# A change to a kernel

A Trainium2 kernel in Tile. Each change is traced through the code before it is run; then its result is given, and at the end why.

## The inputs

From the reference program:

~~~python
D_MODEL = 1024
BATCH = 1
SEQ = 256
DEPTH = 2
HEAD_DIM = 64
A_HEADS = 8
A_KV = 2
B_HEADS = 8
B_KV = 2
C_HEADS = 16
D_FF = 2816
GRID_W = 64
Q_BLOCK = 128
WINDOW = 128
NA_KH = 8
NA_KW = 16
ROPE_THETA = 10000.0
EPS = 1e-6
EVEN_IN = (A_HEADS + 2 * A_KV + B_HEADS + 2 * B_KV) * HEAD_DIM
EVEN_OUT = (A_HEADS + B_HEADS) * HEAD_DIM
ODD_IN = 3 * C_HEADS * HEAD_DIM
ODD_OUT = C_HEADS * HEAD_DIM
NEG_INF = -1e30
DEPTH_2 = 1
N_ATTN_HEADS = 8
ATTN_HEAD_DIM = 64
ATTN_WIDTH = N_ATTN_HEADS * ATTN_HEAD_DIM
N_REC_HEADS = 4
REC_HEAD_DIM = 128
REC_WIDTH = N_REC_HEADS * REC_HEAD_DIM
D_MIX = ATTN_WIDTH + REC_WIDTH
IN_COLS = 3 * ATTN_WIDTH + N_ATTN_HEADS + 4 * REC_WIDTH
CONV_WIDTH = 3
FOX_BLOCK = 128
HGRN_CHUNK = 64
LN_EPS = 1e-5
RMS_EPS = 1e-6
DEEPNORM_ALPHA = (2.0 * DEPTH_2) ** 0.25
DEEPNORM_BETA = (8.0 * DEPTH_2) ** -0.25
_drawn_inputs = setup_inputs
def setup_inputs(seed=0):
    out = dict(first_inputs(seed))
    for name, value in second_inputs(seed + 1).items():
        if name != "x":
            out[name + "_2"] = value
    return out
def setup_inputs(seed=0):
    import zlib
    import numpy as np
    out = dict(_drawn_inputs(seed))
    spreads = {}
    factors = {'a_q_norm': 6.509,
     'a_k_norm': 7.196,
     'b_sink': 8.0,
     'c_rel_bias': 3.087,
     'fox_f_bias_2': 4.666,
     'fox_norm_g_2': 3.433,
     'hgrn_norm_g_2': 6.089,
     'ln_mix_b_2': 2.846,
     'conv_b_2': 8.0,
     'ln_ffn_b_2': 2.737}
    for name, (base, spread) in spreads.items():
        noise = np.random.default_rng([zlib.crc32(name.encode()), seed]).standard_normal(out[name].shape)
        drawn = base * np.exp(spread * noise) if base else spread * noise
        out[name] = __import__('jax').numpy.asarray(drawn.astype(out[name].dtype))
    for name, factor in factors.items():
        out[name] = (out[name] * factor).astype(out[name].dtype)
    return out
~~~

## The kernel

This version passes the check below. Parts that the changes do not touch are left out, as marked.

~~~python
import math
from contextlib import ExitStack, nullcontext
import numpy as np
import concourse.bass as bass
import concourse.tile as tile
from concourse import mybir
from concourse.masks import make_identity
F32 = mybir.dt.float32
F32R = mybir.dt.float32r
AF = mybir.ActivationFunctionType
ALU = mybir.AluOpType
AX = mybir.AxisListType
P = 128
T = 256
D = 1024
DFF = 2816
KD = D // P
KF = DFF // P
BLK = 1024
NSLOT = 23
LOOK = 6
NWB = 5
NRAW = 5
NC1 = 14
NC2 = 7
NDEF = 6
MF = 0
FB = 0
EP = 1
R1 = 1
R2 = 1
P0 = 5
P1 = 16
PM = 2
S1 = 5
B1 = 8
S2 = 5
B2 = 8
COLS = ["ffn1_norm0", "mix_norm0", "ffn2_norm0", "ffn1_norm1", "mix_norm1", "ffn2_norm1",
        "final_norm", "ln_emb_g", "ln_emb_b", "fox_g", "hgrn_g", "ln_mix_g", "ln_mix_b",
        "conv0", "conv1", "conv2", "convb"]
COLW = [8] * 9 + [4, 4, 8, 8] + [44] * 4
COLO = {n: int(sum(COLW[:i])) for i, n in enumerate(COLS)}
NCOL = int(sum(COLW))
def _cols(w, starts, width=P):
    return [w[:, s:s + width] for s in starts]
def _wt(w, c0):
    return w[:, c0:c0 + P].reshape(KD, P, P).transpose(1, 0, 2).reshape(1, P, BLK)
def _ws(w):
    n = w.shape[1]
    assert n == 512
    k = w.shape[0] // P
    return w.reshape(k // 2, 2, P, n).transpose(0, 2, 1, 3).reshape(k // 2, P, BLK)
def _wd(w):
    k, m = w.shape[0] // P, w.shape[1] // P
    t = w.reshape(k, P, m, P).transpose(2, 0, 1, 3).reshape(m * k // 8, 8, P, P)
    return t.transpose(0, 2, 1, 3).reshape(m * k // 8, P, BLK)
def _wo(w):
    h = w.shape[0] // 2
    return np.concatenate([_wd(w[:h]), _wd(w[h:])])
def _ffn_blocks(wg, wu, wd):
    out = []
    for i in range(KF):
        out += [_wt(wg, i * P), _wt(wu, i * P)]
    out.append(_wd(wd))
    return np.concatenate(out)
def stage_blocks(stage, a):
    if stage in ("ffn10", "ffn20", "ffn11", "ffn21"):
        n, l = stage[:4], int(stage[4])
        return _ffn_blocks(a[f"{n}_w_gate"][l], a[f"{n}_w_up"][l], a[f"{n}_w_down"][l])
    if stage == "mix0":
        w, wo = a["even_w_in"][0], a["even_w_out"][0]
        hs = [w[:, i * 64:(i + 1) * 64] for i in range(24)]
        qa, ka, va, qb, kb, vb = hs[:8], hs[8:10], hs[10:12], hs[12:20], hs[20:22], hs[22:24]
        cat = lambda l: np.concatenate(l, axis=1)
        wor = wo.reshape(2, 8, 64, D)[:, HORD].reshape(D, D)
        return np.concatenate([_ws(cat(ka + va + kb + vb)), _ws(cat([qa[i] for i in HORD])),
                               _ws(cat([qb[i] for i in HORD])), _wo(wor)])
    if stage == "mix1":
        w = a["odd_w_qkv"][0]
        out = [_ws(w[:, 2 * D:2 * D + 512]), _ws(w[:, 2 * D + 512:])]
        for t in range(KD):
            out += [_wt(w, t * P), _wt(w, D + t * P)]
        return np.concatenate(out + [_wo(a["odd_w_out"][0])])
    if stage == "mix2":
        w = a["w_in_2"][0]
        qa, ka, va, qr = 0, 512, 1024, 1544
        fr, ir, gr = 2056, 2568, 3080
        out = [_wt(w, qr + t * P) for t in range(4)]
        out += [_wt(w, ka + t * P) for t in range(2)]
        out += [_ws(w[:, fr:fr + 512]), _ws(w[:, ir:ir + 512])]
        out += [_wt(w, ka + t * P) for t in range(2, 4)]
        out += [_wt(w, qa + t * P) for t in range(4)]
        out += [_ws(w[:, va:va + 512]), _ws(w[:, gr:gr + 512])]
        wo = a["w_o_2"][0]
        return np.concatenate(out + [_wo(wo)])
    if stage == "ffn2":
        w, wd = a["w_up_2"][0], a["w_down_2"][0]
        out = []
        for i in range(KF):
            out += [_wt(w, i * P), _wt(w, DFF + i * P)]
        t = np.concatenate([wd[:, c:c + 256].reshape(KF, P, 256) for c in (512, 768)])
        t = t.reshape(KF // 2, 4, P, 256).transpose(0, 2, 1, 3).reshape(KF // 2, P, BLK)
        return np.concatenate(out + [_ws(wd[:, :512]), t])
    raise KeyError(stage)
HORD = [0, 4, 1, 5, 2, 6, 3, 7]
STAGE_NBLK = {"ffn10": 66, "ffn20": 66, "ffn11": 66, "ffn21": 66, "mix0": 20, "mix1": 32, "mix2": 36, "ffn2": 66}
def _rope_tables():
    f = np.float32
    def cs(pos, dim):
        inv = (f(10000.0) ** (-np.arange(0, dim, 2, dtype=f) / f(dim))).astype(f)
        ang = (pos.astype(f)[:, None] * inv[None, :]).astype(f)
        return np.cos(ang).astype(f), np.sin(ang).astype(f)
    pos = np.arange(T)
    cr, sr = cs(pos // 64, 32)
    cc, sc = cs(pos % 64, 32)
    c1, s1 = cs(pos, 64)
    ca = np.concatenate([cr, cr, cc, cc], 1)
    sa = np.concatenate([-sr, sr, -sc, sc], 1)
    cb = np.concatenate([c1, c1], 1)
    sb = np.concatenate([-s1, s1], 1)
    t = np.stack([ca, sa, cb, sb], 1).reshape(2, P, 4 * 64)
    return np.ascontiguousarray(t.transpose(1, 0, 2)).reshape(P, 512)
def _band_mask():
    q, k = np.arange(T)[:, None], np.arange(T)[None, :]
    m = np.where(np.abs(q - k) <= 128, 0.0, -1e30).astype(np.float32)
    return np.ascontiguousarray(m.reshape(2, P, T).transpose(1, 0, 2)).reshape(P, 512)
def mix0_inputs(a):
    sw = np.concatenate([np.arange(16, 32), np.arange(16), np.arange(48, 64), np.arange(32, 48)])
    g = [a["a_q_norm"][0], a["a_q_norm"][0][sw], a["a_k_norm"][0], a["a_k_norm"][0][sw]]
    g = np.concatenate(g + [a["b_sink"][0][HORD]])
    return {"m0tab": np.concatenate([_rope_tables(), _band_mask()], 1),
            "m0row": np.ascontiguousarray(np.broadcast_to(g, (P, g.size)))}
def col_inputs(a):
    c = lambda v: v.reshape(-1, P).T
    return np.ascontiguousarray(np.concatenate([
        c(a["ffn1_norm"][0]), c(a["mix_norm"][0]), c(a["ffn2_norm"][0]),
        c(a["ffn1_norm"][1]), c(a["mix_norm"][1]), c(a["ffn2_norm"][1]),
        c(a["final_norm"]), c(a["ln_emb_g_2"]), c(a["ln_emb_b_2"]),
        c(a["fox_norm_g_2"][0]), c(a["hgrn_norm_g_2"][0]),
        c(a["ln_mix_g_2"][0]), c(a["ln_mix_b_2"][0]),
        c(a["conv_w_2"][0, 0]), c(a["conv_w_2"][0, 1]), c(a["conv_w_2"][0, 2]),
        c(a["conv_b_2"][0])], axis=1))
def mix1_inputs(a):
    c, w = np.arange(64)[:, None], np.arange(64)[None, :]
    cs = np.clip(c - 8, 0, 48)
    m = np.where((w >= cs) & (w < cs + 16), 0.0, -1e30).astype(np.float32)
    mask = np.tile(m, (2, 4))
    q, k = np.arange(T)[:, None], np.arange(T)[None, :]
    ri = k // 64 - q // 64 + 7
    ci = np.clip(k % 64 - q % 64 + 15, 0, 30)
    b = a["c_rel_bias"][0][:, ri, ci].reshape(KD, 2, 2, P, T)
    return {"m1mask": mask, "m1bias": np.ascontiguousarray(b.transpose(0, 3, 1, 2, 4)).reshape(KD, P, BLK)}
LEVELS = [64, 32, 16, 8, 4, 2, 1]
# ... lines 155 to 170 left out
def ffn2_inputs(a):
    return {"f2g": np.ascontiguousarray(a["ln_ffn_g_2"].reshape(1, D)),
            "f2b": np.ascontiguousarray(a["ln_ffn_b_2"].reshape(1, D))}
def host_arrays(a, stages):
    w = np.concatenate([stage_blocks(s, a) for s in stages])
    x = a["x"].reshape(T, KD, P).transpose(2, 1, 0)
    return {"wst": w, "xT": np.ascontiguousarray(x), "cols": col_inputs(a), **mix0_inputs(a), **mix1_inputs(a),
            **mix2_inputs(a), **ffn2_inputs(a)}
class K:
    def __init__(self, tc, ctx, aps, stages):
        self.tc, self.nc, self.aps, self.ctx = tc, tc.nc, aps, ctx
        pool = lambda n, b, **k: ctx.enter_context(tc.tile_pool(name=n, bufs=b, **k))
# ... lines 183 to 193 left out
    def slot(self, name, dt=F32, shape=(P, BLK)):
        t = self.sp.tile([P, BLK], dt, tag="slot", name=name, bufs=NSLOT)
        return t
    def tmp(self, tag, n, bufs=2, dt=F32):
        if n == T:
            return self.tp.tile([P, T], dt, tag="c1", name=tag, bufs=NC1)
        if n == 2 * T:
            return self.tp.tile([P, 2 * T], dt, tag="c2", name=tag, bufs=NC2)
        return self.tp.tile([P, n], dt, tag=tag, name=tag, bufs=bufs)
    def mm_ps(self):
        return self.pp.tile([P, 512], F32, tag="mm", name="mm", bufs=4)
    def six_ps(self):
        self.n6 = (self.n6 + 1) % 6
        return self.sc_ps() if self.n6 >= 4 else self.mm_ps()
    def sc_ps(self):
        return self.pp.tile([P, 512], F32, tag="sc", name="sc", bufs=2)
    def aux_ps(self):
        return self.pp.tile([P, 512], F32, tag="tr", name="aux", bufs=2)
    def load_unit(self, parts=1):
        if self.next_unit >= self.nblk:
            return
        u = self.next_unit
        self.next_unit += 1
        r = self.wp.tile([P, BLK], F32, tag="raw", name="raw", bufs=NRAW)
        n = BLK // parts
        for c in range(0, BLK, n):
            self.nc.sync.dma_start(out=r[:, c:c + n], in_=self.aps["wst"][u][:, c:c + n])
        self.raw[u] = r
    def load_late(self, out, src):
        with self.tc.issue_after(self.first_norm.ins):
            self.nc.gpsimd.dma_start(out=out, in_=src)
    def on_pool(self, b):
        n = b - (self.nblk - STAGE_NBLK["ffn2"])
        return P0 <= n < P1 and n % PM == 0
    def prep(self, parts=1):
# ... lines 229 to 233 left out
        wh = self.wp.tile([P, BLK], F32R, tag="wh", name="wh", bufs=NWB)
        wl = self.wp.tile([P, BLK], F32R, tag="wl", name="wl", bufs=NWB)
# ... lines 236 to 243 left out
    def block(self):
        b = self.cur
        self.cur += 1
        while self.next_prep < min(self.nblk, b + LOOK):
            self.prep()
        return self.ready.pop(b)
    def mm3(self, ps, wh, wl, xh, xl, first, last):
        mm = self.nc.tensor.matmul
        mm(ps, wh, xh, start=first, stop=False)
        mm(ps, wh, xl, start=False, stop=False)
        mm(ps, wl, xh, start=False, stop=last)
    def proj_t(self, ps):
        wh, wl = self.block()
        for k in range(KD):
            s = slice(k * P, (k + 1) * P)
            self.mm3(ps, wh[:, s], wl[:, s], self.xh(k), self.xl(k), k == 0, k == KD - 1)
    def proj_n(self, ps, after=None):
# ... lines 261 to 272 left out
    def mm3n(self, ps, xh, xl, wh, wl, first, last):
        mm = self.nc.tensor.matmul
        mm(ps, xh, wh, start=first, stop=False)
        mm(ps, xh, wl, start=False, stop=False)
        mm(ps, xl, wh, start=False, stop=last)
    def xh(self, k):
        return self.xht[k // 4][:, (k % 4) * T:(k % 4 + 1) * T]
    def xl(self, k):
        return self.xlt[k // 4][:, (k % 4) * T:(k % 4 + 1) * T]
    def x(self, k):
        return self.xt[:, k * T:(k + 1) * T]
    def col(self, n, j):
        o = COLO[n] + j
        return self.cols[:, o:o + 1]
    def setup(self):
        nc = self.nc
        self.xt = self.cp.tile([P, KD * T], F32, name="xt")
        self.cols = self.cp.tile([P, NCOL], F32, name="cols")
# ... lines 291 to 300 left out
        for _ in range(NRAW - 1):
            self.load_unit()
        self.ident = self.cp.tile([P, P], F32, name="ident")
        make_identity(nc, self.ident)
        nident = self.cp.tile([P, P], F32, name="nident")
        nc.vector.tensor_scalar(out=nident, in0=self.ident, scalar1=-1.0, scalar2=None, op0=ALU.mult)
        self.eye = {1.0: self.ident, -1.0: nident}
        self.ones = self.cp.tile([P, P], F32, name="ones")
        nc.vector.memset(self.ones, 1.0)
        self.eps = self.cp.tile([P, 3], F32, name="eps")
# ... lines 311 to 313 left out
    def norm_begin(self):
        self.xht = [self.slot(f"xh{i}", F32R) for i in range(2)]
        self.xlt = [self.slot(f"xl{i}", F32R) for i in range(2)]
# ... lines 317 to 330 left out
    def stat_cols(self, maps):
        ps = self.aux_ps()
        n = len(maps)
        for tt in range(2):
            for i, a in enumerate(maps):
                self.nc.tensor.matmul(ps[:, tt * n + i:tt * n + i + 1], a[:, tt * P:(tt + 1) * P],
                                      self.ones[:, 0:1], start=True, stop=True)
        return ps[:, :2 * n]
    def rsqrt(self, ss, scale, out, eps=0, ln=True):
        nc = self.nc
        n = out.shape[1]
        y, u, t = [self.tmp(f"nw{i}", 16, 3)[:, :n] for i in range(3)]
        nc.scalar.activation(u, ss, AF.Identity, scale=scale, bias=self.eps[:, eps:eps + 1])
        nc.scalar.activation(y, u, AF.Ln)
        self.last_exp = nc.scalar.activation(y, y, AF.Exp, scale=-0.5)
        nc.gpsimd.tensor_tensor(out=t, in0=y, in1=y, op=ALU.mult)
        nc.gpsimd.tensor_tensor(out=t, in0=t, in1=u, op=ALU.mult)
        nc.gpsimd.tensor_scalar(out=t, in0=t, scalar1=-0.5, scalar2=1.5, op0=ALU.mult, op1=ALU.add)
        nc.gpsimd.tensor_tensor(out=out, in0=t, in1=y, op=ALU.mult)
        return out
    def bcast_in(self, cols, sign=(1.0,)):
        dg = self.tmp("dg", len(cols) * T)
        for i, c in enumerate(cols):
            for tt in range(2):
                o = i * T + tt * P
                self.nc.scalar.activation(dg[:, o:o + P], self.eye[sign[i]], AF.Copy, scale=c[:, tt:tt + 1])
        return dg
    def bcast_out(self, dg, name):
        n = dg.shape[1]
        ps = self.aux_ps()
        self.nc.tensor.matmul(ps[:, :n], self.ones, dg, start=True, stop=True)
        out = self.tmp(name, n)
        self.nc.scalar.activation(out, ps[:, :n], AF.Copy)
        return out
    def bcast(self, cols, name):
        return self.bcast_out(self.bcast_in(cols), name)
    def norm_end(self, bcast=True):
        ss = self.stat_cols([self.acc])
        self.rcol = self.rsqrt(ss, 1.0 / D, self.tmp("rc", 2, 2))
        if bcast:
            self.rb = self.bcast([self.rcol], "rb")
    def ln_exp_tables(self):
        with self.tc.issue_after(self.last_act.ins):
            self.nc.scalar.preload_act_table_set("natural_log_exp_and_others")
    def ffn(self, next_gain):
# ... lines 376 to 398 left out
        for j in range(KD):
# ... lines 400 to 412 left out
            else:
                self.trans_tile(j)
    def head_scores(self, qT, kT, sc):
        ps = self.sc_ps().rearrange("p (a b) -> p a b", a=2)
        for qt in range(2):
            self.nc.tensor.matmul(ps[:, qt], qT[:, qt * P:(qt + 1) * P], kT, start=True, stop=True)
        return ps
    def head_exp(self, src, nm, den):
        nc = self.nc
        p = self.tmp("p", 2 * T).rearrange("p (a b) -> p a b", a=2)
        for qt in range(2):
            nc.scalar.activation(p[:, qt], src[:, qt], AF.Exp, bias=nm[:, qt:qt + 1],
                                 accum_out=den[:, qt:qt + 1])
        return p
    def head_norm(self, p, den):
        nc = self.nc
        rd = self.tmp("rd", 2, 3)
        nc.vector.reciprocal(rd, den)
        for qt in range(2):
            nc.vector.tensor_scalar(out=p[:, qt], in0=p[:, qt], scalar1=rd[:, qt:qt + 1],
                                    scalar2=None, op0=ALU.mult)
    def head_T(self, p):
        nc = self.nc
        ps = self.aux_ps().rearrange("p (a b) -> p a b", a=2)
        for qt in range(2):
            for kt in range(2):
                nc.tensor.transpose(ps[:, kt, qt * P:(qt + 1) * P], p[:, qt, kt * P:(kt + 1) * P], self.ident)
        pT = self.tmp("pT", 2 * T).rearrange("p (a b) -> p a b", a=2)
        nc.scalar.activation(pT, ps, AF.Copy)
        return pT
    def head_pv(self, po, pT, v, half):
        for kt in range(2):
            self.nc.tensor.matmul(po[half * 64:half * 64 + 64, :T], v[kt], pT[:, kt],
                                  start=kt == 0, stop=kt == 1)
    def split_tile(self, dh, dl, src):
        self.nc.scalar.activation(dh, src, AF.Copy)
        self.nc.vector.tensor_tensor(out=dl, in0=src, in1=dh.bitcast(F32), op=ALU.subtract)
# ... lines 450 to 471 left out
    def mix0(self, next_gain):
# ... lines 473 to 475 left out
        row = self.ap_.tile([P, 264], F32, tag="m0row", name="m0row", bufs=1)
# ... lines 477 to 486 left out
        CS = lambda n, tt: gq[:, n, tt]
        sink = row[:, 256:264]
        nsink = self.tmp("nsink", 8, 1)
        nc.vector.tensor_scalar(out=nsink, in0=sink, scalar1=-1.0, scalar2=None, op0=ALU.mult)
        def proj(dst, after=None):
            ps = [self.mm_ps() for _ in range(2)]
            for _ in self.proj_n(ps, after):
                pass
            for tt in range(2):
                nc.scalar.activation(dst[:, tt], ps[tt], AF.Copy, scale=self.rcol[:, tt:tt + 1])
        def rms(src, h, tagn):
            ss = self.tmp("ss" + tagn, 2 * h, 1)
            for tt in range(2):
                sq = self.tmp("w2", 512, 2)[:, :h * 64]
                nc.gpsimd.tensor_tensor(out=sq, in0=src[:, tt], in1=src[:, tt], op=ALU.mult)
                nc.vector.tensor_reduce(out=ss[:, tt * h:(tt + 1) * h],
                                        in_=sq.rearrange("p (h d) -> p h d", d=64), axis=AX.X, op=ALU.add)
            rr = self.rsqrt(ss, 1.0 / 64, self.tmp("rr" + tagn, 2 * h, 1))
            for tt in range(2):
                v = src[:, tt].rearrange("p (h d) -> p h d", d=64)
                nc.vector.tensor_tensor(out=v, in0=v, op=ALU.mult,
                                        in1=rr[:, tt * h:(tt + 1) * h].unsqueeze(2).to_broadcast([P, h, 64]))
        def rot(src, dst, h, n, sub):
            for tt in range(2):
                C, S = gq[:, n, tt, 0], gq[:, n, tt, 1]
# ... lines 512 to 519 left out
                SS = S.rearrange("p (g s d) -> p g s d", g=g, s=2).unsqueeze(1).to_broadcast([P, h, g, 2, sub // 2])
# ... lines 521 to 523 left out
                nc.vector.tensor_tensor(out=dst[:, tt], in0=dst[:, tt], in1=t, op=ALU.add)
        def tr(src, c0, dst, scale):
            ps = self.aux_ps().rearrange("p (a b) -> p a b", a=2)
            for tt in range(2):
                nc.tensor.transpose(ps[:, 0, tt * P:(tt + 1) * P], src[:, tt, c0:c0 + P], self.ident)
            nc.scalar.activation(dst, ps[:, 0], AF.Copy, scale=scale)
# ... lines 530 to 533 left out
        kT = self.slot("kT").rearrange("p (n c) -> p n c", n=4)
        qT = [self.slot(f"qT{i}").rearrange("p (n c) -> p n c", n=4) for i in range(2)]
        proj(kv, lambda: self.norm_end(False))
        ka, kb = kv[:, :, 0:128], kv[:, :, 256:384]
# ... lines 538 to 551 left out
        OH = lambda t: oh[t // 4][:, (t % 4) * T:(t % 4 + 1) * T]
        OL = lambda t: ol[t // 4][:, (t % 4) * T:(t % 4 + 1) * T]
        def soft_a(i, ps):
            nm, den = self.tmp("nm", 2, 3), self.tmp("den", 2, 3)
            nc.vector.tensor_reduce(out=nm, in_=ps, axis=AX.X, op=ALU.max, negate=True)
            p = self.head_exp(ps, nm, den)
            self.head_norm(p, den)
            return p
# ... lines 560 to 575 left out
        def head(b, t, half):
            r = slice(64 * half, 64 * half + 64)
            c = 128 + 256 * b + 64 * half
            return lambda: (qT[b][r, t], kT[r, b], [kv[:, kt, c:c + 64] for kt in range(2)], 4 * b + t, half)
        hs = [head(0, t, half) for t in range(4) for half in range(2)]
        for i, _ in enumerate(self.attention(hs, soft_a, OH, OL)):
# ... lines 582 to 587 left out
        for _ in self.out_half(OH, OL, 1, next_gain):
            pass
    def mix1(self, next_gain):
        nc = self.nc
        mask = self.ap_.tile([P, T], F32, tag="m1m", name="m1m", bufs=1)
        self.load_late(mask, self.aps["m1mask"])
        bias = {}
        def load_bias(t):
            b = self.slot("m1b")
            nc.gpsimd.dma_start(out=b, in_=self.aps["m1bias"][t])
            b3 = b.rearrange("p (n k) -> p n k", n=4)
            nc.gpsimd.tensor_tensor(out=b3, in0=b3, in1=mask.unsqueeze(1).to_broadcast([P, 4, T]), op=ALU.add)
            bias[t] = b3
# ... lines 601 to 612 left out
        OH = lambda t: oh[t // 4][:, (t % 4) * T:(t % 4 + 1) * T]
        OL = lambda t: ol[t // 4][:, (t % 4) * T:(t % 4 + 1) * T]
        qk = {}
        def qkproj():
            for t in range(KD):
                q, k = self.tmp("qT", T, 2), self.tmp("kT", T, 2)
                pq = self.mm_ps()[:, :T]
                yield from self.proj_t_steps(pq)
                nc.vector.scalar_tensor_tensor(out=q, in0=pq, scalar=0.125, in1=self.rb,
                                               op0=ALU.mult, op1=ALU.mult)
                pk = self.mm_ps()[:, :T]
                yield from self.proj_t_steps(pk)
                nc.vector.tensor_tensor(out=k, in0=pk, in1=self.rb, op=ALU.mult)
                qk[t] = (q, k)
# ... lines 627 to 642 left out
        def head(t, half):
            r = slice(64 * half, 64 * half + 64)
            c = (2 * t + half) % 8 * 64
            return lambda: (qk[t][0][r], qk[t][1][r], [v[t // 4][:, kt, c:c + 64] for kt in range(2)], t, half)
        main = qkproj()
        for _ in range(4):
# ... lines 649 to 651 left out
        self.interleave(main, att, stop_main=True)
        self.interleave(self.out_half(OH, OL, 0, None), att)
        self.norm_begin()
        for _ in self.out_half(OH, OL, 1, next_gain):
            pass
    def ln_begin(self):
        self.lacc = None
    def ln_tile(self, z, w):
        nc = self.nc
        if self.lacc is None:
            self.lacc = z, w
            return
        acc = self.tmp("lacc", 2 * T, 2)
        for i, v in enumerate((z, w)):
            nc.gpsimd.tensor_tensor(out=acc[:, i * T:i * T + T], in0=v, in1=self.lacc[i], op=ALU.add)
        self.lacc = acc[:, :T], acc[:, T:]
    def ln_end(self, eps, g, b, ndef, SPOS, BPOS):
# ... lines 669 to 671 left out
        with self.tc.manual_schedule(engines={mybir.EngineType.PE}):
# ... lines 673 to 682 left out
            A = self.rsqrt(q, 1.0, self.tmp("lA", 2, 2), eps)
# ... lines 684 to 700 left out
    def ln_apply(self, g, b, tiles):
        nc = self.nc
        for j in tiles:
            x = self.x(j)
            e = nc.gpsimd if j % 2 else nc.vector
            e.tensor_tensor(out=x, in0=self.mb, in1=x, op=ALU.subtract)
            e.tensor_tensor(out=x, in0=x, in1=self.nAb, op=ALU.mult)
            nc.scalar.activation(x, x, AF.Identity, scale=self.col(g, j), bias=self.col(b, j))
            nc.scalar.activation(self.xh(j), x, AF.Copy)
            nc.vector.tensor_tensor(out=self.xl(j), in0=x, in1=self.xh(j).bitcast(F32), op=ALU.subtract)
# ... lines 711 to 723 left out
    def def_tile(self, j, gain):
        nc = self.nc
        o = (j % 3) * 258
        h, l = self.dh[j // 3][:, o:o + T], self.dl[j // 3][:, o:o + T]
        nc.scalar.activation(h, self.x(j), AF.Copy, scale=gain)
        nc.vector.scalar_tensor_tensor(out=l, in0=self.x(j), scalar=gain, in1=h.bitcast(F32),
                                       op0=ALU.mult, op1=ALU.subtract)
    def def_proj(self, i):
        ps = self.six_ps()
        self.dps[i] = ps
        wh, wl = self.block()
        for k in range(KD):
            s = slice(k * P, (k + 1) * P)
            o = (k % 3) * 258
            self.mm3(ps[:, :258], wh[:, s], wl[:, s], self.dh[k // 3][:, o:o + 258],
                     self.dl[k // 3][:, o:o + 258], k == 0, k == KD - 1)
            if k % 2 == 1:
                yield i if k == KD - 1 else None
    def def_out(self, i):
        nc = self.nc
        ps = self.dps.pop(i)
        wb = self.tmp("wgb", 2, 4)
        nc.vector.tensor_copy(wb, ps[:, 256:258])
        v = self.tmp("dv", T)
        nc.vector.scalar_tensor_tensor(out=v, in0=self.mb, scalar=wb[:, 0:1], in1=ps[:, :T],
                                       op0=ALU.mult, op1=ALU.subtract)
        nc.gpsimd.tensor_tensor(out=v, in0=v, in1=self.nAb, op=ALU.mult)
        return v, wb[:, 1:2]
    def trans_tile(self, j):
        nc = self.nc
        if j == 0:
# ... lines 755 to 758 left out
            nc.vector.tensor_tensor(out=self.g2, in0=g, in1=g, op=ALU.mult)
            nc.vector.tensor_scalar(out=self.g2, in0=self.g2, scalar1=1e-5, scalar2=None, op0=ALU.add)
            nc.vector.tensor_tensor(out=self.gg, in0=g, op=ALU.mult,
                                    in1=self.cols[:, COLO["ln_emb_g"]:COLO["ln_emb_g"] + KD])
# ... lines 763 to 769 left out
    def trans(self):
        return self.ln_end(2, "ln_emb_g", "ln_emb_b", 6, S1, B1)
    def mix2(self, first):
        nc = self.nc
        ALPHA = 2.0 ** 0.25
        fa = self.ap_.tile([P, 64], F32, tag="m2fa", name="m2fa", bufs=1)
        self.load_late(fa, self.aps["m2fa"])
        fb = self.ap_.tile([P, 1], F32, tag="m2fb", name="m2fb", bufs=1)
        self.load_late(fb[:8], self.aps["m2fb"])
        tri = self.ap_.tile([P, P], F32, tag="m2tri", name="m2tri", bufs=1)
        self.load_late(tri, self.aps["m2tri"])
        msk = self.ap_.tile([P, BLK], mybir.dt.uint8, tag="m2msk", name="m2msk", bufs=1)
# ... lines 782 to 786 left out
        for tt in range(2):
            pf = self.slot("patf")
            nc.gpsimd.dma_start(out=pf, in_=self.aps["m2pat"][tt])
            pat.append((pf, self.slot("patr", F32R)))
        qrT = self.slot("qrT").rearrange("p (h t) -> p h t", h=4)
        for t in range(4):
            v, b = first[t]
            self.last_act = nc.scalar.activation(qrT[:, t], v, AF.Silu, bias=b)
        fq, fk = [self.slot(n).rearrange("p (h t) -> p h t", h=4) for n in ("fq", "fk")]
        for t in range(2):
            v, b = first[4 + t]
            nc.scalar.activation(fk[:, t], v, AF.Identity, bias=b)
        self.ln_exp_tables()
        with self.tc.issue_after(self.last_act.ins):
            for pf, pr in pat:
                nc.scalar.activation(pr, pf, AF.Copy)
        pat = [pr for _, pr in pat]
        ps = self.aux_ps()
        for k in range(KD):
            nc.tensor.matmul(ps[:8, :T], fa[:, k * 8:(k + 1) * 8], self.x(k), start=k == 0, stop=k == KD - 1)
        nf, na, ng = [self.tmp(n, T, 1)[:8] for n in ("s", "sg", "hp")]
        nc.vector.tensor_scalar(out=nf, in0=ps[:8, :T], scalar1=fb[:8], scalar2=-1.0, op0=ALU.add, op1=ALU.mult)
        nc.vector.scalar_tensor_tensor(out=na, in0=nf, scalar=-1.0, in1=nf, op0=ALU.mult, op1=ALU.min)
        nc.scalar.activation(na, na, AF.Exp)
        nc.scalar.activation(na, na, AF.Ln, bias=1.0)
        nc.vector.scalar_tensor_tensor(out=ng, in0=nf, scalar=0.0, in1=na, op0=ALU.max, op1=ALU.add)
        ncs = self.tmp("t", T, 2)[:8]
        on8 = self.tmp("on8", T, 1)[:8]
        nc.vector.memset(on8, 1.0)
        nc.vector.tensor_tensor_scan(out=ncs, data0=on8, data1=ng, initial=0.0, op0=ALU.mult, op1=ALU.add)
        scr = self.dp.tile([8, T], F32, name="scr")
        nc.gpsimd.dma_start(out=scr, in_=ncs)
        nat = lambda n, dt=F32: self.slot(n, dt).rearrange("p (t c) -> p t c", t=2)
        pf = [self.mm_ps() for _ in range(2)]
        for _ in self.proj_n(pf):
            pass
        f, lf, kr = nat("f"), nat("lf"), nat("kr")
        for tt in range(2):
# ... lines 825 to 835 left out
        for tt in range(2):
            self.split_tile(lh[:, tt], ll[:, tt], lf[:, tt])
        def projn(dst, fn=AF.Copy):
            ps = [self.mm_ps() for _ in range(2)]
            yield from self.proj_n(ps)
            for tt in range(2):
                nc.scalar.activation(dst[:, tt], ps[tt], fn)
        vr = nat("vr")
        for _ in projn(vr):
            pass
        kT = self.slot("kTr").rearrange("p (h t) -> p h t", h=4)
        for h in range(4):
            ps = self.aux_ps()
            for tt in range(2):
                nc.tensor.transpose(ps[:, tt * P:(tt + 1) * P], kr[:, tt, h * P:(h + 1) * P], self.ident)
            nc.scalar.activation(kT[:, h], ps[:, :T], AF.Copy)
        mixn = [self.slot(f"mix{tt}") for tt in range(2)]
        ssr = self.tmp("ssr", 8, 1)
        va = nat("va")
        sg = nat("sgr")
        def main():
            for dst, t, sc in [(fk, 2, 1.0), (fk, 3, 1.0)] + [(fq, t, 0.125) for t in range(4)]:
                ps = self.mm_ps()[:, :T]
                yield from self.proj_t_steps(ps)
                nc.scalar.activation(dst[:, t], ps, AF.Copy, scale=sc)
            yield from projn(va)
        def hgrn():
            for h in range(4):
                E = [self.slot(f"E{tt}").rearrange("p (l t) -> p l t", l=8) for tt in range(2)]
                for tt in range(2):
                    for hf in range(2):
                        ps = self.mm_ps()
                        c = slice(hf * 512, (hf + 1) * 512)
                        hs = slice(h * P, (h + 1) * P)
                        nc.tensor.matmul(ps, lh[:, tt, hs], pat[tt][:, c], start=True, stop=False)
                        nc.tensor.matmul(ps, ll[:, tt, hs], pat[tt][:, c], start=False, stop=True)
                        nc.scalar.activation(E[tt][:, hf * 4:hf * 4 + 4], ps.rearrange("p (l t) -> p l t", l=4), AF.Exp)
                    yield
                k3 = kT[:, h].rearrange("p (t c) -> p t c", t=2)
                q3 = qrT[:, h].rearrange("p (t c) -> p t c", t=2)
                nc.vector.tensor_tensor(out=E[0][:, 7], in0=E[0][:, 7], in1=k3[:, 0], op=ALU.mult)
                nc.vector.tensor_tensor(out=E[1][:, 7], in0=E[1][:, 7], in1=q3[:, 1], op=ALU.mult)
                for l, B in enumerate(LEVELS):
                    for o, src in ((0, k3), (1, q3)):
                        for tt in range(2):
                            v = E[tt][:, l].rearrange("p (n s b) -> p n s b", s=2, b=B)[:, :, o]
                            s = src[:, tt].rearrange("p (n s b) -> p n s b", s=2, b=B)[:, :, o]
                            e = nc.gpsimd if (l * 4 + o * 2 + tt) % 8 < EP else nc.vector
                            e.tensor_tensor(out=v, in0=v, in1=s, op=ALU.mult)
                yield
                A = self.ap_.tile([P, 3, P], F32, tag="A", name="A", bufs=2)
                nc.gpsimd.memset(A, 0.0)
                for l2 in range(4):
                    ps = self.sc_ps().rearrange("p (a b) -> p a b", a=2)
                    for li in range(2):
                        l = 2 * l2 + li
                        for tt in range(2):
                            a, b = (E[tt][:, l], E[tt][:, l]) if l < 7 else (k3[:, tt], q3[:, tt])
                            nc.tensor.matmul(ps[:, li, tt * P:(tt + 1) * P], a, b, start=True, stop=True)
                        nc.vector.copy_predicated(A[:, 0:2], msk[:, l].unsqueeze(1).to_broadcast([P, 2, P]),
                                                  ps[:, li].rearrange("p (t c) -> p t c", t=2))
                    yield
                ps = self.aux_ps()
                nc.tensor.matmul(ps[:, :P], E[0][:, 7], E[1][:, 7], start=True, stop=True)
                nc.scalar.activation(A[:, 2], ps[:, :P], AF.Copy)
                yield
                ps = self.aux_ps()
                hs = slice(h * P, (h + 1) * P)
                nc.tensor.matmul(ps[:, 0:P], A[:, 0], vr[:, 0, hs], start=True, stop=True)
                nc.tensor.matmul(ps[:, P:2 * P], A[:, 2], vr[:, 0, hs], start=True, stop=False)
                nc.tensor.matmul(ps[:, P:2 * P], A[:, 1], vr[:, 1, hs], start=False, stop=True)
                for tt in range(2):
                    o = mixn[tt][:, 512 + h * P:512 + (h + 1) * P]
                    nc.vector.tensor_copy(o, ps[:, tt * P:(tt + 1) * P])
                    jk = self.tmp("jk", P, 2)
                    nc.scalar.activation(jk, ps[:, tt * P:(tt + 1) * P], AF.Square,
                                         accum_out=ssr[:, tt * 4 + h:tt * 4 + h + 1])
                yield
        def mixT(dst, src, gain):
            ps = self.aux_ps()
            for tt in range(2):
                nc.tensor.transpose(ps[:, tt * P:(tt + 1) * P], mixn[tt][:, src * P:(src + 1) * P], self.ident)
            nc.scalar.activation(OH(dst), ps[:, :T], AF.Copy, scale=gain)
            nc.vector.scalar_tensor_tensor(out=OL(dst), in0=ps[:, :T], scalar=gain, in1=OH(dst).bitcast(F32),
                                           op0=ALU.mult, op1=ALU.subtract)
        def hgrn_end(rr):
            for h in range(4):
                for tt in range(2):
                    o = mixn[tt][:, 512 + h * P:512 + (h + 1) * P]
                    nc.vector.scalar_tensor_tensor(out=o, in0=o, scalar=rr[:, tt * 4 + h:tt * 4 + h + 1],
                                                   in1=sg[:, tt, h * P:(h + 1) * P], op0=ALU.mult, op1=ALU.mult)
            for t in range(4):
                mixT(4 + t, 4 + t, self.col("hgrn_g", t))
        kd = self.slot("kd").rearrange("p (h k) -> p h k", h=8)
        kb = [self.slot(f"kb{g}").rearrange("p (h k) -> p h k", h=4) for g in range(2)]
        def fox_bias():
            for g in range(2):
                h = slice(4 * g, 4 * g + 4)
                nc.gpsimd.dma_start(out=kb[g], in_=scr[h, :].partition_broadcast(P))
                t = tri.unsqueeze(1).to_broadcast([P, 4, P])
                nc.gpsimd.tensor_tensor(out=kd[:, h], in0=kb[g][:, :, :P], in1=t, op=ALU.add)
                nc.gpsimd.tensor_tensor(out=kb[g][:, :, P:], in0=kb[g][:, :, P:], in1=t, op=ALU.add)
        den = self.tmp("fden", 16, 1)
        def fox():
            n = 8
            st = {}
            for i in range(n + 3):
                if i < n:
                    r = slice(64 * (i % 2), 64 * (i % 2) + 64)
                    q, k = fq[r, i // 2], fk[r, i // 2]
                    ps = self.sc_ps().rearrange("p (a b) -> p a b", a=2)
                    nc.tensor.matmul(ps[:, 0, :P], q[:, :P], k[:, :P], start=True, stop=True)
                    nc.tensor.matmul(ps[:, 1], q[:, P:], k, start=True, stop=True)
                    nm = self.tmp("nm", 2, 3)
                    mx = self.tmp("mx", 2, 3)
                    for qt, b in enumerate((kd[:, i], kb[i // 4][:, i % 4])):
                        w = b.shape[1]
                        nc.vector.tensor_tensor_reduce(out=ps[:, qt, :w], in0=ps[:, qt, :w], in1=b,
                                                       scale=1.0, scalar=-3e38, op0=ALU.add, op1=ALU.max,
                                                       accum_out=mx[:, qt:qt + 1])
                    nc.vector.tensor_scalar(out=nm, in0=mx, scalar1=-1.0, scalar2=None, op0=ALU.mult)
                    p = self.tmp("p", 2 * T).rearrange("p (a b) -> p a b", a=2)
                    for qt, w in enumerate((P, T)):
# ... lines 959 to 961 left out
                    st[i] = [p, None]
                yield
                j = i - 2
                if 0 <= j < n:
# ... lines 966 to 973 left out
                if 0 <= j < n:
                    p, pT = st.pop(j)
                    if j % 4 == 0:
                        po = self.mm_ps().rearrange("p (t h d) -> p t h d", t=2, h=4)
                    c = slice(j * 64, (j + 1) * 64)
                    nc.tensor.matmul(po[:, 0, j % 4], pT[:, :P], va[:, 0, c], start=True, stop=True)
                    nc.tensor.matmul(po[:, 1, j % 4], pT[:, P:2 * P], va[:, 0, c], start=True, stop=False)
                    nc.tensor.matmul(po[:, 1, j % 4], pT[:, 2 * P:], va[:, 1, c], start=False, stop=True)
                    if j % 4 == 3:
                        g = j // 4
# ... lines 984 to 987 left out
                        for tt in range(2):
# ... lines 989 to 993 left out
                            nc.gpsimd.tensor_tensor(out=sq, in0=o, in1=o, op=ALU.mult)
                            nc.vector.tensor_reduce(out=ss[:, tt * 4:tt * 4 + 4], axis=AX.X, op=ALU.add,
                                                    in_=sq.rearrange("p (h d) -> p h d", h=4))
                        rr = self.rsqrt(ss, 1.0 / 64, self.tmp("frr", 8, 2))
                        for tt in range(2):
                            o3 = mixn[tt][:, g * 256:g * 256 + 256].rearrange("p (h d) -> p h d", h=4)
                            nc.vector.tensor_tensor(out=o3, in0=o3, op=ALU.mult,
                                                    in1=rr[:, tt * 4:tt * 4 + 4].unsqueeze(2).to_broadcast([P, 4, 64]))
                        for t in range(2):
                            mixT(2 * g + t, 2 * g + t, self.col("fox_g", 2 * g + t))
                yield
        oh = [self.slot(f"oh{i}", F32R) for i in range(2)]
        ol = [self.slot(f"ol{i}", F32R) for i in range(2)]
        OH = lambda t: oh[t // 4][:, (t % 4) * T:(t % 4 + 1) * T]
        OL = lambda t: ol[t // 4][:, (t % 4) * T:(t % 4 + 1) * T]
        side = hgrn()
        PEs = lambda f: self.tc.manual_schedule(engines={mybir.EngineType.PE}) if f else nullcontext()
        with PEs(MF & 1):
            if FB == 0:
                fox_bias()
            self.interleave(main(), side, stop_main=True, ratio=R1)
        if FB == 1:
            fox_bias()
        with PEs(MF & 2):
            self.interleave(fox(), side, ratio=R2)
        for _ in projn(sg):
            pass
        rr = self.rsqrt(ssr, 1.0 / P, self.tmp("rrr", 8, 1))
        with self.tc.issue_after(self.last_exp.ins):
            for tt in range(2):
                self.last_act = nc.scalar.activation(sg[:, tt], sg[:, tt], AF.Silu)
        self.ln_exp_tables()
        hgrn_end(rr)
        for _ in self.out_half(OH, OL, 0, None, ALPHA, six=True):
            pass
        self.ln_begin()
        self.def_begin("ln_mix_g", "ln_mix_b")
        for _ in self.out_half(OH, OL, 1, None, None, True):
            pass
        return self.ln_end(1, "ln_mix_g", "ln_mix_b", NDEF, S2, B2)
    def ffn2(self, first):
        nc = self.nc
        hh = [self.slot(f"hh{i}", F32R) for i in range(6)]
        hl = [self.slot(f"hl{i}", F32R) for i in range(6)]
        h = lambda t, k: t[k // 4][:, (k % 4) * T:(k % 4 + 1) * T]
        x2 = [self.slot(f"x2n{i}") for i in range(2)]
        for i in range(KF):
            y = []
            for u in range(2):
                c = u * KF + i
                t = self.tmp("s" if u == 0 else "sg", T)
                if 2 * i + u < len(first):
                    ps, b = first[2 * i + u]
                    nc.scalar.activation(ps, ps, AF.Identity, bias=b)
                else:
                    ps = self.six_ps()[:, :T]
                    self.proj_t(ps)
                nc.scalar.activation(t, ps, AF.Identity, scale=self.col("conv2", c), bias=self.col("convb", c))
                nc.vector.scalar_tensor_tensor(out=t[:, 1:], in0=ps[:, :T - 1], scalar=self.col("conv1", c),
                                               in1=t[:, 1:], op0=ALU.mult, op1=ALU.add)
                nc.vector.scalar_tensor_tensor(out=t[:, 2:], in0=ps[:, :T - 2], scalar=self.col("conv0", c),
                                               in1=t[:, 2:], op0=ALU.mult, op1=ALU.add)
                y.append(t)
            self.last_act = nc.scalar.activation(y[0], y[0], AF.Gelu)
            hp = self.tmp("hp", T)
# ... lines 1059 to 1074 left out
        for gi, (c0, cw) in enumerate(((0, 512), (512, 256), (768, 256))):
            ps = [self.mm_ps()[:, :cw] for _ in range(2)]
            held = []
            for k in range(KF):
# ... lines 1079 to 1082 left out
                w = wh[:, o:o + cw], wl[:, o:o + cw]
                late = gi == 2 and k >= KF - 16
                if late:
                    held.append((k, w))
                for tt in range(1 if late else 2):
                    self.down(ps[tt], h, hh, hl, k, tt, w)
            for tt in range(2):
# ... lines 1090 to 1092 left out
                x = x2[tt][:, c0:c0 + cw]
                nc.vector.tensor_tensor(out=x, in0=ps[tt], in1=x, op=ALU.add)
                nc.vector.bn_stats(out=st[:, tt, gi], in_=x)
                if gi == 2:
                    self.ffn2_out(tt, x2[tt], st[:, tt], gb)
    def ffn2_out(self, tt, x2, st, gb):
# ... lines 1099 to 1107 left out
        for i, c in enumerate(cs):
            x = x2[:, c]
            if i == 2:
                nc.scalar.activation(x, x, AF.Copy, scale=rr)
                nc.gpsimd.tensor_tensor(out=x, in0=x, in1=gb[1][:, c], op=ALU.add)
            else:
                nc.vector.scalar_tensor_tensor(out=x, in0=x, scalar=rr, in1=gb[1][:, c],
                                               op0=ALU.mult, op1=ALU.add)
            if i % 2:
                c = slice(c.stop - 512, c.stop)
                nc.sync.dma_start(out=self.aps["out"][0, tt * P:(tt + 1) * P, c], in_=x2[:, c])
    def down(self, ps, h, hh, hl, k, tt, w):
        s = slice(tt * P, (tt + 1) * P)
        self.mm3n(ps, h(hh, k)[:, s], h(hl, k)[:, s], *w, k == 0, k == KF - 1)
    def proj_t_steps(self, ps):
        wh, wl = self.block()
        for k in range(KD):
            s = slice(k * P, (k + 1) * P)
            self.mm3(ps, wh[:, s], wl[:, s], self.xh(k), self.xl(k), k == 0, k == KD - 1)
            if k % 4 == 3:
                yield
    def out_half(self, oh, ol, half, gain, alpha=None, ln=False, six=False):
        nc = self.nc
        n = 0
        for j in range(KD):
            ps = (self.six_ps() if six else self.mm_ps())[:, :T]
            for k in range(4):
                if n % 8 == 0:
# ... lines 1136 to 1139 left out
                if k % 2 == 1:
                    yield
            x = self.x(j)
            if alpha is not None:
# ... lines 1144 to 1148 left out
            if ln:
# ... lines 1150 to 1152 left out
                self.def_tile(j, self.col("ln_mix_g", j))
    def interleave(self, main, side, stop_main=False, ratio=1):
        live = [main] + [side] * ratio
        while live:
            for g in list(live):
                if g not in live:
                    continue
                try:
                    next(g)
                except StopIteration:
                    live = [o for o in live if o is not g]
                    if g is main and stop_main:
                        return
# ... lines 1166 to 1180 left out
STAGES = ["ffn10", "mix0", "ffn20", "ffn11", "mix1", "ffn21", "mix2", "ffn2"]
def kernel(**inputs):
# ... lines 1183 to 1188 left out
    for n, v in arrays.items():
        aps[n] = nc.dram_tensor(n, v.shape, mybir.dt.from_np(v.dtype), kind="ExternalInput").ap()
    aps["out"] = nc.dram_tensor("out", (1, T, D), F32, kind="ExternalOutput").ap()
# ... lines 1192 to 1197 left out
~~~

## The check

Each version is built for the chip and then run in the instruction-level simulator with its race detector on. The run must end, and the outputs must be finite and agree with the reference within bounds. A version can fail by a data race, a semaphore race, a deadlock, NaN or inf, wrong values, a read of memory that it has not written, or a refusal by the build. The simulator fills memory that was never written with NaN and refuses most reads of bytes that still belong to an earlier tile. Tile gives a tile its slot at its first write; tiles of one tag take their slots in the order in which the code first writes them, while other ready work may be reordered; a deadlock over slots is found when the kernel is built.

## Change 1, to the kernel above

~~~diff
--- before.py
+++ after.py
@@ -24,11 +24,16 @@
 NC1 = 14
 NC2 = 7
 NDEF = 6
-MF = 0
-FB = 0
+ORD = ["q0", "va", "q1", "k2", "q2", "k3", "q3", "sg"]
+HSC = 0
+FSC = 0
+WM = 10
+WA = 10
+WB = 10
+WF = 10
+SB = 0
+SF = 4
 EP = 1
-R1 = 1
-R2 = 1
 P0 = 5
 P1 = 16
 PM = 2
@@ -89,9 +94,12 @@
         out = [_wt(w, qr + t * P) for t in range(4)]
         out += [_wt(w, ka + t * P) for t in range(2)]
         out += [_ws(w[:, fr:fr + 512]), _ws(w[:, ir:ir + 512])]
-        out += [_wt(w, ka + t * P) for t in range(2, 4)]
-        out += [_wt(w, qa + t * P) for t in range(4)]
-        out += [_ws(w[:, va:va + 512]), _ws(w[:, gr:gr + 512])]
+        for d in ORD:
+            if len(d) == 2 and d[1].isdigit():
+                out.append(_wt(w, (qa if d[0] == "q" else ka) + int(d[1]) * P))
+            else:
+                c = {"va": va, "sg": gr}[d]
+                out.append(_ws(w[:, c:c + 512]))
         wo = a["w_o_2"][0]
         return np.concatenate(out + [_wo(wo)])
     if stage == "ffn2":
@@ -854,14 +862,23 @@
         va = nat("va")
         sg = nat("sgr")
         def main():
-            for dst, t, sc in [(fk, 2, 1.0), (fk, 3, 1.0)] + [(fq, t, 0.125) for t in range(4)]:
+            for d in ORD:
+                if d == "va":
+                    yield from projn(va)
+                    continue
+                if d == "sg":
+                    yield from projn(sg)
+                    continue
+                dst, t, sc = (fq if d[0] == "q" else fk), int(d[1]), (0.125 if d[0] == "q" else 1.0)
                 ps = self.mm_ps()[:, :T]
                 yield from self.proj_t_steps(ps)
                 nc.scalar.activation(dst[:, t], ps, AF.Copy, scale=sc)
-            yield from projn(va)
-        def hgrn():
+        hsc = [self.sc_ps, self.mm_ps, self.six_ps][HSC]
+        fsc = [self.sc_ps, self.mm_ps, self.six_ps][FSC]
+        hE = {}
+        def hgrn_a():
             for h in range(4):
-                E = [self.slot(f"E{tt}").rearrange("p (l t) -> p l t", l=8) for tt in range(2)]
+                hE[h] = E = [self.slot(f"E{tt}").rearrange("p (l t) -> p l t", l=8) for tt in range(2)]
                 for tt in range(2):
                     for hf in range(2):
                         ps = self.mm_ps()
@@ -883,10 +900,17 @@
                             e = nc.gpsimd if (l * 4 + o * 2 + tt) % 8 < EP else nc.vector
                             e.tensor_tensor(out=v, in0=v, in1=s, op=ALU.mult)
                 yield
+        def hgrn_b():
+            for h in range(4):
+                while h not in hE:
+                    yield
+                E = hE.pop(h)
+                k3 = kT[:, h].rearrange("p (t c) -> p t c", t=2)
+                q3 = qrT[:, h].rearrange("p (t c) -> p t c", t=2)
                 A = self.ap_.tile([P, 3, P], F32, tag="A", name="A", bufs=2)
                 nc.gpsimd.memset(A, 0.0)
                 for l2 in range(4):
-                    ps = self.sc_ps().rearrange("p (a b) -> p a b", a=2)
+                    ps = hsc().rearrange("p (a b) -> p a b", a=2)
                     for li in range(2):
                         l = 2 * l2 + li
                         for tt in range(2):
@@ -943,7 +967,7 @@
                 if i < n:
                     r = slice(64 * (i % 2), 64 * (i % 2) + 64)
                     q, k = fq[r, i // 2], fk[r, i // 2]
-                    ps = self.sc_ps().rearrange("p (a b) -> p a b", a=2)
+                    ps = fsc().rearrange("p (a b) -> p a b", a=2)
                     nc.tensor.matmul(ps[:, 0, :P], q[:, :P], k[:, :P], start=True, stop=True)
                     nc.tensor.matmul(ps[:, 1], q[:, P:], k, start=True, stop=True)
                     nm = self.tmp("nm", 2, 3)
@@ -1006,18 +1030,23 @@
         ol = [self.slot(f"ol{i}", F32R) for i in range(2)]
         OH = lambda t: oh[t // 4][:, (t % 4) * T:(t % 4 + 1) * T]
         OL = lambda t: ol[t // 4][:, (t % 4) * T:(t % 4 + 1) * T]
-        side = hgrn()
-        PEs = lambda f: self.tc.manual_schedule(engines={mybir.EngineType.PE}) if f else nullcontext()
-        with PEs(MF & 1):
-            if FB == 0:
-                fox_bias()
-            self.interleave(main(), side, stop_main=True, ratio=R1)
-        if FB == 1:
-            fox_bias()
-        with PEs(MF & 2):
-            self.interleave(fox(), side, ratio=R2)
-        for _ in projn(sg):
-            pass
+        fox_bias()
+        gens = [[main(), WM, 0], [hgrn_a(), WA, 0], [hgrn_b(), WB, SB], [fox(), WF, SF]]
+        tick = 0
+        while gens:
+            for g in list(gens):
+                if tick < g[2]:
+                    continue
+                g.append(0) if len(g) == 3 else None
+                g[3] += g[1]
+                while g[3] >= 10:
+                    g[3] -= 10
+                    try:
+                        next(g[0])
+                    except StopIteration:
+                        gens.remove(g)
+                        break
+            tick += 1
         rr = self.rsqrt(ssr, 1.0 / P, self.tmp("rrr", 8, 1))
         with self.tc.issue_after(self.last_exp.ins):
             for tt in range(2):
~~~

### Trace

1. The diff, hunk by hunk.
 - Constants: MF, FB, R1 and R2 go. ORD, HSC, FSC, WM, WA, WB, WF, SB and SF come in.
 - `stage_blocks("mix2")`: the weight blocks after `fr`/`ir` now follow ORD.
 - `main()`: walks ORD, writes `fq`, `fk`, `va` and now `sg`, using tag "mm" PSUM.
 - `hgrn()` is split: `hgrn_a` fills the E tiles (tag "slot"), and `hgrn_b` reads them, writes A, `mixn` and `ssr`, and uses "sc" and "tr" PSUM. Dictionary `hE` passes E between them.
 - `fox()`: the score PSUM comes from `fsc()`, index 0, which is `sc_ps`.
 - Driver: four generators advance by tick. `fox` starts at tick 4, the others at 0. The separate `projn(sg)` loop is gone.

2. Weight stream. ORD is q0, va, q1, k2, q2, k3, q3, sg. Host side, a `q` or `k` entry gives one `_wt` block, and `va` or `sg` gives a `_ws` of a 1024x512 matrix, which is 4 blocks. That sums to 6 x 1 + 2 x 4 = 14. The old list was 2 + 4 + 4 + 4 = 14, so `STAGE_NBLK["mix2"]` = 36 still holds.
 Device side, `main()` consumes in ORD with one `block()` per `proj_t_steps`. No other generator calls `block()` in its printed lines. For q2 the host takes `qa + 2*P` and the device writes `fq[:, 2]` with scale 0.125. For k3 it is `ka + 3*P`, `fk[:, 3]`, scale 1.0. The two orders agree.

3. Removed names. R1, R2, MF and FB were read only in the removed driver lines; `PEs` and `side` go with them. `hsc` and `fsc` are bound before their closures run. No dangling name is left in the printed lines.

4. Operands of the moved `sg` projection. It writes `sg[:, tt]` from two mm tiles by ScalarE with AF.Copy, which reads PSUM legally. `sg` is a "slot" tile from `nat("sgr")`, first read by the Silu activation after the tick loop. The loop ends only when every generator is exhausted, so the projection precedes that read in program order. This closes.

5. Driver arithmetic. Each entry has weight 10. At tick 0, `g.append(0)` gives `g[3]` = 0, then `g[3] += 10`, and the inner `while` runs one `next`. So each started generator advances once per tick, in the order main, hgrn_a, hgrn_b, fox. Removing from `gens` while iterating over `list(gens)` is safe.

6. `hgrn_a` at tick 0. The first statement for h = 0 is `hE[h] = E = [self.slot(f"E{tt}")...]`. It then runs tt = 0 with hf = 0 and 1: two pairs of matmuls and two `AF.Exp` writes, `E[0][:, 0:4]` and `E[0][:, 4:8]`. The `yield` stands inside the tt loop, after the hf loop, so the generator stops there. Nothing has been written to `E[1]`, and no level product with `k3` or `q3` has been made. Those come later:
 - tick 1: the Exp writes of `E[1]`, then the second yield;
 - tick 2: the products over `E[0][:, 7]`, `E[1][:, 7]` and all of LEVELS, then the third yield;
 - tick 3: h = 1 begins.

7. `hgrn_b` at tick 0. Does it hold until E is complete? Its guard is `while h not in hE: yield`. `hgrn_a` ran earlier in the same tick and put key 0 in at its first statement, so the guard is false at once. SB = 0 does not delay it. `E = hE.pop(0)` follows, then the A memset, then l2 = 0, li = 0, l = 0:
 - tt = 0: `matmul(ps[:, 0, 0:128], E[0][:, 0], E[0][:, 0])` reads bytes that the Exp wrote but that have not been multiplied;
 - tt = 1: `matmul(ps[:, 0, 128:256], E[1][:, 0], E[1][:, 0])` reads a tile to which no instruction emitted so far writes.
 li = 1 repeats this for level 1. Hence the guard tests the existence of the list, not its contents.

8. Can automatic ordering rescue step 7? Dependencies are tracked from the access history in emission order. A read emitted before the only writer finds no producer to wait on, and the later Exp would be ordered after the read, not before it. `E[1]` also gets its slot only at its first write, which is emitted at tick 1. The read thus touches a tile with no slot or no contents of its own. Nothing in `hgrn_b` yields between the pop and these matmuls. The ordering is fixed by Python, so it is the same on every schedule.

9. A middle trip. At tick 1 `hgrn_b` runs l2 = 1, after `E[1]` has its Exp but before the tick 2 products. At tick 2 the products are emitted before l2 = 2. Even with step 7 ignored, levels 0 to 3 of head 0 would be formed from unscaled exponentials, so their scores would be wrong. `hgrn_b` takes six advances per head, so head 1 is popped on its call at tick 6. `hgrn_a` finished head 1 at tick 5, so that head is whole. Head 2 is popped at tick 12 and head 3 at tick 18, after `hgrn_a` has finished them at ticks 8 and 11. Only head 0 is hit.

10. Slot pressure. `hgrn_a` advances three times per head and `hgrn_b` six, so E tiles of later heads accumulate: by tick 9 the heads 1, 2 and 3 can all be live, six slots where the single generator exposed two at a time. Whether 23 suffice depends partly on left-out allocations, so this stays open, and it would add a fault, not remove one.

11. `fox` against `main`. `fox` starts at tick 4; `fq[:, 0]` is emitted at tick 2, and `fk[:, 0:2]` comes from `first`, so i = 0 and i = 1 are served. For i = 2 it needs `fq[:, 1]`, which follows the va projection. The number of yields in `proj_n` and in the unprinted part of `fox` decides this. With N yields in `proj_n`, `fq[:, 1]` is emitted at tick 4 + N, and `fox` has no guard of its own. The deciding lines are left out, so no conclusion is drawn.

12. PSUM "mm". `main` holds two tiles in `projn`, `fox` holds one `po` over four heads, and `hgrn_a` uses one that it finishes before its yield: four at most, equal to bufs=4. "sc" tiles are filled and consumed within one advance for `hgrn_b`. No printed line shows a cycle.

13. Weighing. The reads of `E[1]` at tick 0 are certain. The unscaled levels of step 9 would give wrong values, but the unwritten read comes earlier and alone fails the check. A builder could conceivably reject a tile read before its first write, which keeps a small share for a refusal. The expected first failure is a read of memory that was never written, in head 0 of `hgrn_b`.

Verdict before the run: it reads memory that it has not written, or goes out of bounds (chance of passing: 2 in 100).

### Result

The version read memory that it had not written, or went out of bounds.

~~~text
RuntimeError: Attempt to read data for sbuf tensor E1_12706 (id: 1874) accessed memory that's potentially conflicting with
  - dh2_11427 (line 203, 
~~~

## Trying a fix

Steps 6 and 7 found it: `E1_12706` (id 1874) is head 0's `E[1]`, read unwritten. Its bytes conflict with `dh2_11427`, whose entry carries line 203; the message is cut there. `hE` should publish finished tiles, and `fox` likewise gets `fq`, `fk` and `va` guards.

~~~diff
--- before.py
+++ after.py
@@ -866,4 +866,5 @@
                 if d == "va":
                     yield from projn(va)
+                    got.add(d)
                     continue
                 if d == "sg":
@@ -874,10 +875,14 @@
                 yield from self.proj_t_steps(ps)
                 nc.scalar.activation(dst[:, t], ps, AF.Copy, scale=sc)
+                got.add(d)
         hsc = [self.sc_ps, self.mm_ps, self.six_ps][HSC]
         fsc = [self.sc_ps, self.mm_ps, self.six_ps][FSC]
         hE = {}
+        got = {"k0", "k1"}
         def hgrn_a():
             for h in range(4):
-                hE[h] = E = [self.slot(f"E{tt}").rearrange("p (l t) -> p l t", l=8) for tt in range(2)]
+                while hE:
+                    yield
+                E = [self.slot(f"E{tt}").rearrange("p (l t) -> p l t", l=8) for tt in range(2)]
                 for tt in range(2):
                     for hf in range(2):
@@ -900,4 +905,5 @@
                             e = nc.gpsimd if (l * 4 + o * 2 + tt) % 8 < EP else nc.vector
                             e.tensor_tensor(out=v, in0=v, in1=s, op=ALU.mult)
+                hE[h] = E
                 yield
         def hgrn_b():
@@ -905,5 +911,5 @@
                 while h not in hE:
                     yield
-                E = hE.pop(h)
+                E = hE[h]
                 k3 = kT[:, h].rearrange("p (t c) -> p t c", t=2)
                 q3 = qrT[:, h].rearrange("p (t c) -> p t c", t=2)
@@ -922,4 +928,5 @@
                 ps = self.aux_ps()
                 nc.tensor.matmul(ps[:, :P], E[0][:, 7], E[1][:, 7], start=True, stop=True)
+                hE.pop(h)
                 nc.scalar.activation(A[:, 2], ps[:, :P], AF.Copy)
                 yield
@@ -965,4 +972,6 @@
             st = {}
             for i in range(n + 3):
+                while i < n and not got.issuperset(("va", f"q{i // 2}", f"k{i // 2}")):
+                    yield
                 if i < n:
                     r = slice(64 * (i % 2), 64 * (i % 2) + 64)
~~~

`hE[h]` now appears after the Exp writes and products, and `fox` waits for its operands. Popping after the last E read keeps one pair of E tiles in emission, as before the change, so the 23 slots should hold. `main` never waits, so both guards end. The remaining risk is a slot or PSUM cycle, with `main`, `fox` and both halves live together, likely settled by left-out lines. Chance of passing: 80 in 100.

The patched version passed the check.

The patched version passed in the simulator and was not run on a chip. It cures the early read and adds more order than that cure needs: `while hE:` ends `hgrn_a`'s run-ahead, and asking for `"va"` holds back scores that do not read it. That test could stand before the `va` matmuls. "so both guards end" misses that `hgrn_b`'s pop ends `while hE:`. The need for `fox`'s guard rests on left-out yields; no run tested it alone.

## Why change 1 failed

The rule comes from the check: the simulator refuses most reads of bytes that still belong to an earlier tile. The ordering comes from the code: a read emitted ahead of every write to its tile has no producer to wait for. In the passing kernel one `hgrn` generator held both parts, so every E write and product was emitted before the level matmuls.

A chip would give wrong values too (not run): the code leaves nothing that puts Exp results in `E[1]` before the matmul, so leftover bytes would enter the scores. The Trainium skill's architecture page says engines run in parallel and synchronize only through semaphores.

The trace in hindsight. The verdict before the run was right, and step 7 decided it.

Step 10 is false in its count: "by tick 9 the heads 1, 2 and 3 can all be live, six slots". At tick 9 head 3 has written only `E[0]`, so five slots; the sixth comes at tick 10. That run-ahead did not stop the build: a deadlock over slots is found when the kernel is built, and change 1 reached the simulator, so 23 slots sufficed there; the patched version's `while hE:` allows one head's pair at a time.

Step 9's second fault, levels 0 to 3 of head 0 read unscaled, is absent from the patched version. Step 11 rested on left-out lines. The patched version guards `fox`, so its pass does not show whether `fox` would have read too early.

To carry over. When one generator is split into producer and consumer passing tiles through a dictionary, check that the consumer cannot find the key and read before the producer has emitted every write that the read needs, and run the first tick by hand against every yield inside the producer.
